# A change to a kernel

A Trainium2 kernel in Tile. Each change is traced through the code before it is run; then its result is given, and at the end why.

## The inputs

From the reference program:

~~~python
D_MODEL = 2048
BATCH = 1
SEQ = 512
DEPTH = 1
DEC_BATCH = 8
DEC_SEQ = 1
PAST_LEN = 4096
PAGE_SIZE = 128
HEAD_DIM = 64
D_MIX = D_MODEL
D_ATTN = D_MIX // 2
D_CONV = D_MIX - D_ATTN
N_HEADS = D_ATTN // HEAD_DIM
CONV_GROUPS = D_CONV // HEAD_DIM
CONV_WIDTH = 3
D_FF = 4 * D_MODEL
DILATED_CONFIGS = ((128, 1), (512, 4), (2048, 16))
ATTN_WINDOW = max(w for w, _ in DILATED_CONFIGS)
N_BUCKETS = 32
MAX_DISTANCE = 2048
Q_BLOCK = 128
EPS = 1e-6
ATTN_SCALE = HEAD_DIM ** -0.5
D_IN = 3 * D_ATTN + 3 * D_CONV
kernel_name = "hymba_dilated_swa_shortconv_decoder_step"
_drawn_inputs = setup_inputs
def setup_inputs(seed: int = 0) -> dict:
    key = jax.random.key(seed)
    ks = jax.random.split(key, 17)
    wb = min(ATTN_WINDOW, PAST_LEN)
    f32 = jnp.float32
    def nrm(k, shape, scale=1.0):
        return jax.random.normal(k, shape, f32) * scale
    return {
        "x_prompt": nrm(ks[0], (BATCH, SEQ, D_MODEL)),
        "x_sample": nrm(ks[1], (DEC_BATCH, DEC_SEQ, D_MODEL)),
        "state_attn_k": nrm(ks[2], (DEPTH, DEC_BATCH, wb, N_HEADS, HEAD_DIM)),
        "state_attn_v": nrm(ks[3], (DEPTH, DEC_BATCH, wb, N_HEADS, HEAD_DIM)),
        "state_conv": nrm(ks[4], (DEPTH, DEC_BATCH, CONV_WIDTH - 1, D_CONV)),
        "rel_bias": nrm(ks[5], (N_BUCKETS, N_HEADS), 0.5),
        "norm_mix": 1.0 + nrm(ks[6], (DEPTH, D_MODEL), 0.05),
        "w_in": nrm(ks[7], (DEPTH, D_MODEL, D_IN), D_MODEL ** -0.5),
        "q_norm": 1.0 + nrm(ks[8], (DEPTH, HEAD_DIM), 0.05),
        "k_norm": 1.0 + nrm(ks[9], (DEPTH, HEAD_DIM), 0.05),
        "conv_w": nrm(ks[10], (DEPTH, CONV_WIDTH, D_CONV), CONV_WIDTH ** -0.5),
        "attn_out_norm": 1.0 + nrm(ks[11], (DEPTH, D_ATTN), 0.05),
        "conv_out_norm": 1.0 + nrm(ks[12], (DEPTH, D_CONV), 0.05),
        "w_out": nrm(ks[13], (DEPTH, D_MIX, D_MODEL), D_MIX ** -0.5),
        "norm_mlp": 1.0 + nrm(ks[14], (DEPTH, D_MODEL), 0.05),
        "w_up": nrm(ks[15], (DEPTH, D_MODEL, D_FF), D_MODEL ** -0.5),
        "w_down": nrm(ks[16], (DEPTH, D_FF, D_MODEL), 0.8 * D_FF ** -0.5),
    }
def setup_inputs(seed=0):
    import zlib
    import numpy as np
    out = dict(_drawn_inputs(seed))
    spreads = {}
    factors = {}
    for name, (base, spread) in spreads.items():
        noise = np.random.default_rng([zlib.crc32(name.encode()), seed]).standard_normal(out[name].shape)
        drawn = base * np.exp(spread * noise) if base else spread * noise
        out[name] = __import__('jax').numpy.asarray(drawn.astype(out[name].dtype))
    for name, factor in factors.items():
        out[name] = (out[name] * factor).astype(out[name].dtype)
    return out
~~~

## The kernel

This version passes the check below.

~~~python
import math
from collections import deque
from functools import partial
from itertools import chain
from contextlib import ExitStack
import numpy as np
import concourse.bass as bass
import concourse.tile as tile
from concourse import mybir
from concourse._compat import with_exitstack
import concourse._compat as _compat
def _warn_once_fixed(msg, *args, **kwargs):
    kwargs.pop("level", None)
    pass
_compat.warn_once_per_call_stack = _warn_once_fixed
_compat.log.warn_once_per_call_stack = _warn_once_fixed
try:
    import concourse.bass as _b
    _b.log.warn_once_per_call_stack = _warn_once_fixed
except Exception:
    pass
F32 = mybir.dt.float32
F32R = mybir.dt.float32r
AF = mybir.ActivationFunctionType
OP = mybir.AluOpType
AX = mybir.AxisListType
D = 2048
SEQ = 512
NB = 8
TOK = SEQ + NB
HT = TOK // 2
H = 16
E = 64
DA = H * E
FF = 8192
WB = 2048
KT = D // 128
EPS = 1e-6
NEG = -1e30
N_BUCKETS = 32
CONFIGS = ((128, 1), (512, 4), (2048, 16))
LN_EXP_SET = 6
G0 = [128 - p for p in range(128)]
G1 = [512 - 4 * p for p in range(96)] + [0]
G2 = [2048 - 16 * p for p in range(96)]
GROUPS = ((1920, 1, 128), (1536, 4, 96), (0, 16, 96))
NP = (128, 97, 96)
GOFF = (0, 128, 225)
NKEY = 321
def _buckets(dist):
    n_exact = N_BUCKETS // 2
    dist = np.asarray(dist)
    large = n_exact + (np.log(np.maximum(dist, 1) / n_exact) / np.log(2048 / n_exact)
                       * (N_BUCKETS - n_exact)).astype(np.int32)
    large = np.minimum(large, N_BUCKETS - 1)
    return np.where(dist < n_exact, dist, large).astype(np.int32)
def _count(d):
    return sum(1 for w, s in CONFIGS if d >= 0 and d <= w and d % s == 0)
def _dist_constants(dists):
    oh = np.zeros((N_BUCKETS, len(dists)), np.float32)
    lc = np.full((len(dists),), NEG, np.float32)
    bk = _buckets(np.maximum(dists, 0))
    for i, d in enumerate(dists):
        n = _count(d)
        if n:
            oh[bk[i], i] = 1.0
            lc[i] = math.log(n)
    return oh, lc
@with_exitstack
def hymba_kernel(ctx, tc, xT, wi, wo, wu, wd, state_k, state_v, sconv, relb, relrep, ohp, lcp, ohd, lcd,
                 gains, qkg, convw, yT, okT, ovT, ocp, oks, ovs, ocs):
    nc = tc.nc
    V, S, P, T, SP = nc.vector, nc.scalar, nc.gpsimd, nc.tensor, nc.sync
    cst = ctx.enter_context(tc.tile_pool(name="cst", bufs=1))
    sl = ctx.enter_context(tc.tile_pool(name="sl", bufs=3))
    wk = ctx.enter_context(tc.tile_pool(name="wk", bufs=1))
    dr = ctx.enter_context(tc.tile_pool(name="dr", bufs=1, space=bass.MemoryType.DRAM))
    p1 = ctx.enter_context(tc.tile_pool(name="p1", bufs=2, space=bass.MemoryType.PSUM))
    p2_scope = ExitStack()
    p2 = p2_scope.enter_context(tc.tile_pool(name="p2", bufs=2, space=bass.MemoryType.PSUM))
    ctx.enter_context(tc.manual_schedule())
    S.add_instruction(mybir.InstLoadActFuncSet(name=nc.get_next_instruction_name(),
                                               act_func_set_id=LN_EXP_SET, ins=[], outs=[]))
    def wt(shape=(128, 2, HT), name="w"):
        return wk.tile(list(shape), F32, name=name, tag="w", bufs=16)
    def gt(shape, name="g"):
        return wk.tile(list(shape), F32, name=name, tag="g", bufs=4)
    def flat(t):
        return t.rearrange("p a b -> p (a b)")
    R0 = cst.tile([128, 2, 8, 2, HT], F32R, name="R0")
    R1 = cst.tile([128, 2, 8, 2, HT], F32R, name="R1")
    R2 = cst.tile([128, 2, 8, 2, HT], F32R, name="R2", tag="R2")
    R3 = cst.tile([128, 8, 2, HT], F32, name="R3", tag="R3")
    R0f, R1f, R2f = (r.rearrange("p a b c d -> p (a b c d)") for r in (R0, R1, R2))
    stream = []
    stream += [wi[0, 0], wi[8, 0], wi[0, 1], wi[8, 1]]
    for o in [t * 8 + j for j in range(8) for t in (0, 1, 2)][2:] + [t * 8 + j for j in range(8) for t in (3, 5, 4)]:
        stream += [wi[o, 0], wi[o, 1]]
    out_order = [k for i in range(8) for k in (i, i + 8)]
    stream += [wo[1, o] for o in range(16)] + [wo[0, o] for o in out_order]
    NS = len(stream)
    raws, his, los = {}, {}, {}
    pos = [0]
    LA = 2
    CL = (WB - 1) * DA // 16
    CC = CL // 23
    copies = [(src, dst, b, i) for b in range(NB) for src, dst in ((state_k, oks), (state_v, ovs)) for i in range(23)]
    copies = deque(copies)
    def copy_chunk():
        if copies:
            src, dst, b, i = copies.popleft()
            a = bass.AP(tensor=src.tensor, offset=src.offset + (b * WB + 1) * DA + i * CC, ap=[[CL, 16], [1, CC]])
            o = bass.AP(tensor=dst.tensor, offset=dst.offset + b * WB * DA + i * CC, ap=[[CL, 16], [1, CC]])
            SP.dma_start(o, a)
    def load(i):
        if i < NS and i not in raws:
            raws[i] = sl.tile([128, 8, 128], F32, name="raw", bufs=3)
            SP.dma_start(raws[i], stream[i])
    def split_part(i, h):
        S.activation(his[i][:, h], raws[i][:, h], AF.Copy)
        V.tensor_tensor(los[i][:, h], raws[i][:, h], his[i][:, h].bitcast(F32), OP.subtract)
    def split(i):
        if i < NS and i not in his:
            load(i)
            his[i] = sl.tile([128, 8, 128], F32R, name="whi")
            los[i] = sl.tile([128, 8, 128], F32R, name="wlo")
            split_part(i, slice(0, 8))
            del raws[i]
    def next_half():
        i = pos[0]
        pos[0] += 1
        split(i)
        split(i + 1)
        load(i + LA + 1)
        if i >= 12 and not 46 <= i < 96:
            copy_chunk()
            if i % 5 == 0:
                copy_chunk()
        return his.pop(i), los.pop(i)
    bg, bgn = deque(), deque()
    done = {"scores": 0}
    def advance(q):
        while q:
            try:
                next(q[0])
                return
            except StopIteration:
                q.popleft()
    def step():
        for e in bgn:
            e[0] -= 1
        if bgn and bgn[0][0] < 0 and done["scores"] >= bgn[0][1]:
            try:
                next(bgn[0][2])
            except StopIteration:
                bgn.popleft()
        advance(bg)
    def drain():
        while bg or bgn:
            step()
    def wait(n):
        for _ in range(n):
            yield
    def mm():
        return p1.tile([128, 2, 512], F32, name="mm", bufs=2)
    def wtile():
        return p2.tile([128, 512], F32, name="pw", bufs=2)
    def stile():
        return p2.tile([128, 512], F32, name="pS", bufs=2)
    def block(ps, wh, wl, k, xh, xl, start, stop, bgs=True):
        for n, (a, b) in enumerate(((wh, xh), (wh, xl), (wl, xh))):
            for t in range(2):
                T.matmul(ps[t][:, :HT] if isinstance(ps, tuple) else ps[:, t, :HT], a[:, k, :], b[:, t, :],
                         start=start and n == 0, stop=stop and n == 2)
                if bgs and (n, t) in ((1, 0), (2, 1)):
                    step()
        if bgs and k == 3:
            split(pos[0] + 1)
    g_all = cst.tile([128, 3, KT], F32, name="g_all")
    S.dma_start(g_all, gains)
    xt = {}
    def load_x(k):
        xt[k] = wt(name="xt")
        SP.dma_start(xt[k], xT[:, k])
    relt = cst.tile([32, H], F32, name="relt")
    S.dma_start(relt, relb)
    oh = gt([32, 640], name="oh")
    S.dma_start(oh, ohp)
    lc = gt([H, 640], name="lc")
    S.dma_start(lc, lcp)
    load_x(0)
    for i in range(2):
        raws[i] = sl.tile([128, 8, 128], F32, name="raw", bufs=3)
    for h in range(2):
        for i in range(2):
            SP.dma_start(raws[i][:, 4 * h:4 * h + 4], stream[i][:, 4 * h:4 * h + 4])
        load_x(1 + 2 * h)
        load_x(2 + 2 * h)
    load_x(5)
    load(2)
    load_x(6)
    load_x(7)
    qkgt = cst.tile([128, 2], F32, name="qkgt")
    cwt = cst.tile([128, 3, 8], F32, name="cwt")
    sct = cst.tile([128, 8, 2, NB], F32, name="sct")
    ident = cst.tile([128, 128], F32, name="ident")
    P.memset(ident, 1.0)
    P.affine_select(ident, ident, pattern=[[-1, 128]], compare_op=OP.is_equal, fill=0.0, base=0,
                    channel_multiplier=1)
    bd = cst.tile([128, 128], F32R, name="bd")
    V.memset(bd.bitcast(F32), 0.0)
    V.memset(bd[0:64, 0:64].bitcast(F32), 1.0 / E)
    V.memset(bd[64:128, 64:128].bitcast(F32), 1.0 / E)
    ones_d = cst.tile([128, 128], F32, name="ones_d")
    V.memset(ones_d, 1.0 / D)
    st = wtile()
    for _ in range(6):
        T.matmul(st[:, :128], ones_d, ones_d, start=True, stop=True)
    ones_a = cst.tile([128, 128], F32, name="ones_a")
    V.memset(ones_a, 1.0 / DA)
    sel = cst.tile([128, 64], F32, name="sel")
    V.memset(sel, 0.0)
    V.memset(sel[:, 31:32], 1.0)
    epst = cst.tile([128, 1], F32, name="epst")
    V.memset(epst, EPS)
    def rsqrt(out, st, tmp):
        S.activation(tmp, st, AF.Ln, bias=epst)
        S.activation(tmp, tmp, AF.Exp, scale=-0.5)
        V.scalar_tensor_tensor(out, st, EPS, tmp, op0=OP.add, op1=OP.mult)
        V.scalar_tensor_tensor(out, out, -0.5, tmp, op0=OP.mult, op1=OP.mult)
        V.scalar_tensor_tensor(out, out, 1.5, tmp, op0=OP.add, op1=OP.mult)
    def rstd_gen(out, accs, ones, lead=0):
        yield from wait(lead)
        for t in range(2):
            st = wtile()
            for i, acc in enumerate(accs):
                T.matmul(st[:, :HT], ones, acc[:, t, :], start=i == 0, stop=i == len(accs) - 1)
            tmp = wk.tile([128, HT], F32, name="h", bufs=4)
            rsqrt(out[:, t, :], st[:, :HT], tmp)
            yield
    def split_act(hi, lo, src, g):
        S.activation(hi, src, AF.Copy, scale=g)
        V.scalar_tensor_tensor(lo, src, g, hi.bitcast(F32), op0=OP.mult, op1=OP.subtract)
    def xg(k):
        r = R0 if k < 8 else R1
        return r[:, 0, k % 8], r[:, 1, k % 8]
    accs = [wt(name="acc") for _ in range(2)]
    ps0 = [mm(), mm()]
    def x_tile(k):
        if k + 8 < KT:
            load_x(k + 8)
        x = xt.pop(k)
        hi, lo = xg(k)
        split_act(hi, lo, x, g_all[:, 0, k:k + 1])
        acc = accs[k % 2]
        sq = acc if k < 2 else wt(name="sq")
        if k < 2:
            P.tensor_tensor(sq, x, x, OP.mult)
        else:
            S.activation(sq, x, AF.Square)
            V.tensor_tensor(acc, acc, sq, OP.add)
    scr_rr = dr.tile([H, 640], F32, name="scr_rr")
    scr_T = dr.tile([128, 8, 2, 512], F32, name="scr_T")
    scr_qkv = dr.tile([NB, 3, DA], F32, name="scr_qkv")
    in_scr = set()
    def toeplitz(j):
        in_scr.add(j)
        SP.dma_start(scr_T[:, j].rearrange("p h c -> h p c"),
                     bass.AP(tensor=scr_rr.tensor, offset=scr_rr.offset + 2 * j * 640 + 127,
                             ap=[[640, 2], [-1, 128], [1, 512]]))
    def load_T(j):
        assert j in in_scr
        TB[j] = gt([128, 2, 512], name="T")
        SP.dma_start(TB[j], scr_T[:, j])
    rr = gt([H, 640], name="rr")
    def bias_rows(t):
        st = wtile()
        T.matmul(st[:H, :320], relt, oh[:, t * 320:(t + 1) * 320], start=True, stop=True)
        V.tensor_tensor(rr[:, t * 320:(t + 1) * 320], st[:H, :320], lc[:, t * 320:(t + 1) * 320], OP.add)
    rstd = wt(name="rstd")
    for i in range(2):
        his[i] = sl.tile([128, 8, 128], F32R, name="whi")
        los[i] = sl.tile([128, 8, 128], F32R, name="wlo")
    his[3], los[3] = (R2f[:, i * 1024:(i + 1) * 1024].rearrange("p (k n) -> p k n", k=8) for i in range(2))
    x_tile(0)
    for i in range(2):
        split_part(i, slice(0, 4))
    x_tile(1)
    for k in range(KT):
        if k + 2 < KT:
            x_tile(k + 2)
        if k == 0:
            for i in range(2):
                split_part(i, slice(4, 8))
                del raws[i]
            load(3)
        elif k == 3:
            split(2)
            load(4)
            for t_, src in ((qkgt, qkg), (cwt, convw), (sct, sconv)):
                SP.dma_start(t_, src)
        elif k == 5:
            split_part(3, slice(0, 8))
            del raws[3]
            load(5)
            load(6)
        elif k in (7, 8):
            bias_rows(k - 7)
        elif k == 9:
            split(4)
            load(7)
        elif k == 11:
            SP.dma_start(scr_rr, rr)
        elif k == 12:
            split(5)
            toeplitz(0)
            toeplitz(1)
        hi, lo = xg(k)
        for i in range(2):
            wi_ = i + (2 if k >= 8 else 0)
            block(ps0[i], his[wi_], los[wi_], k % 8, hi, lo, k == 0, k == KT - 1, bgs=False)
    for _ in rstd_gen(rstd, accs, ones_d):
        pass
    for i in range(4):
        del his[i], los[i]
    pos[0] = 4
    V.tensor_scalar(qkgt[:, 0:1], qkgt[:, 0:1], E ** -0.5, None, op0=OP.mult)
    qh, ql, kh, kl = (R2f[:, i * TOK:(i + 1) * TOK] for i in range(4))
    pth = R2f[:, 2080:2080 + 2048].rearrange("p (s t) -> p s t", s=4)
    ptl = R2f[:, 4128:4128 + 2048].rearrange("p (s t) -> p s t", s=4)
    vv = R2f[:, 6176:6176 + 1024].rearrange("p (h s c e) -> p h s c e", h=2, s=4, c=2)
    def late(j, tb):
        if tb < 2 and j < 7:
            return flat(R3[:, 7])[:, 128 * tb:128 * tb + 256]
        if tb == 2 and j < 6:
            return flat(R3[:, 6])
        return wt((128, 512), name="lg")
    RAW, TB = {}, {}
    def norm_gen(j, raw, sq, gain, hi, lo, k_out):
        for t in range(2):
            st = wtile()
            for i in range(2):
                T.matmul(st[:, :HT], bd, sq[i][:, t, :], start=i == 0, stop=i == 1)
            yield from wait(3)
            r0 = wk.tile([128, HT], F32, name="h", bufs=4)
            S.activation(r0, st[:, :HT], AF.Ln, bias=epst)
            S.activation(r0, r0, AF.Exp, scale=-0.5)
            t1 = wk.tile([128, HT], F32, name="h", bufs=4)
            V.scalar_tensor_tensor(t1, st[:, :HT], EPS, r0, op0=OP.add, op1=OP.mult)
            V.scalar_tensor_tensor(raw[:, t, :], raw[:, t, :], gain, r0, op0=OP.mult, op1=OP.mult)
            V.scalar_tensor_tensor(t1, t1, -0.5, r0, op0=OP.mult, op1=OP.mult)
            V.scalar_tensor_tensor(raw[:, t, :], t1, 1.5, raw[:, t, :], op0=OP.add, op1=OP.mult)
            yield from wait(3)
        S.activation(hi, flat(raw), AF.Copy)
        V.tensor_tensor(lo, flat(raw), hi.bitcast(F32), OP.subtract)
        if k_out is not None:
            SP.dma_start(k_out, flat(raw)[:, :SEQ])
        done["norm", j] = done.get(("norm", j), 0) + 1
    def attn_gen(j):
        while done.get(("norm", j)) != 2:
            yield
        if j not in TB:
            load_T(j)
        yield from wait(1 if j else 10)
        st = wtile()
        for i in range(3):
            T.transpose(st[:NB, i * 128:(i + 1) * 128], flat(RAW[i, j])[:, SEQ:], ident)
        yield from wait(3)
        stg = wt((NB, 3, 128), name="stg")
        S.activation(stg.rearrange("p a b -> p (a b)"), st[:NB, :384], AF.Copy)
        SP.dma_start(scr_qkv[:, :, j * 128:(j + 1) * 128], stg)
        st = wtile()
        for s in range(4):
            T.transpose(st[:, s * 128:(s + 1) * 128], flat(RAW[2, j])[:, s * 128:(s + 1) * 128], ident)
        yield from wait(3)
        sv = st.rearrange("p (s h e) -> p h s e", s=4, h=2)
        S.activation(vv[:, :, :, 0], sv, AF.Copy)
        V.tensor_tensor(vv[:, :, :, 1], sv, vv[:, :, :, 0].bitcast(F32), OP.subtract)
        yield
        pt = {}
        def products(tbs):
            ss = [stile() for _ in range(2)]
            out, c = {}, 0
            for tb in tbs:
                w = (tb + 1) * 128
                q = slice(tb * 128, (tb + 1) * 128)
                for n, (a, b) in enumerate(((qh, kh), (qh, kl), (ql, kh))):
                    for hp in range(2):
                        r = slice(hp * E, (hp + 1) * E)
                        T.matmul(ss[hp][:, c:c + w], a[r, q], b[r, :w], start=n == 0, stop=n == 2,
                                 skip_group_check=True)
                        out[tb, hp] = ss[hp][:, c:c + w]
                c += w
            return out
        def score(hp, tb, s):
            w = (tb + 1) * 128
            lg = late(j, tb) if hp else wt((128, 512), name="lg")
            sm = wk.tile([128, 4], F32, name="sm", bufs=8)
            V.tensor_tensor_reduce(out=lg[:, :w], in0=s[:, :w], in1=TB[j][:, hp, 512 - w:], scale=1.0, scalar=-3e38,
                                   op0=OP.add, op1=OP.max, accum_out=sm[:, 0:1])
            V.tensor_scalar(sm[:, 1:2], sm[:, 0:1], -1.0, None, op0=OP.mult)
            S.activation(lg[:, :w], lg[:, :w], AF.Exp, bias=sm[:, 1:2], accum_out=sm[:, 2:3])
            pt[hp, tb] = lg, sm
        def norm_p(hp, tb):
            w = (tb + 1) * 128
            lg, sm = pt[hp, tb]
            V.reciprocal(sm[:, 3:4], sm[:, 2:3])
            V.tensor_scalar(lg[:, :w], lg[:, :w], sm[:, 3:4], None, op0=OP.mult)
        def trans(hp, tb):
            lg, sm = pt.pop((hp, tb))
            st = stile() if (hp, tb) in ((0, 3), (1, 0)) else wtile()
            for s in range(tb + 1):
                T.transpose(st[:, s * 128:(s + 1) * 128], lg[:, s * 128:(s + 1) * 128], ident)
            sv = st.rearrange("p (s t) -> p s t", s=4)[:, :tb + 1]
            q = slice(tb * 128, (tb + 1) * 128)
            S.activation(pth[:, :tb + 1, q], sv, AF.Copy)
            V.tensor_tensor(ptl[:, :tb + 1, q], sv, pth[:, :tb + 1, q].bitcast(F32), OP.subtract)
        def pv(hp):
            st = stile()
            for s in range(4):
                for n, b in enumerate((pth, ptl)):
                    T.matmul(st[:, s * 128:], vv[:, hp, s].rearrange("p c e -> p (c e)"), b[:, s, s * 128:],
                             start=s == 0 and n == 0, stop=s == 3 and n == 1, skip_group_check=True)
                yield
            r = slice(hp * E, (hp + 1) * E)
            o = flat(R3[:, j])[r, :SEQ]
            S.activation(o, st[:E, :], AF.Copy)
            V.tensor_tensor(o, st[E:, :], o, OP.add)
            yield
        for tb in range(4):
            if tb != 1:
                ss = products((0, 1) if tb == 0 else (tb,))
            for hp in range(2):
                score(hp, tb, ss[tb, hp])
            yield from wait(4)
            if tb == 3:
                done["scores"] = j + 1
            for hp in range(2):
                norm_p(hp, tb)
            yield from wait(4)
            if tb:
                trans(0, tb - 1)
            yield from wait(3)
        if j < 6:
            toeplitz(j + 2)
        trans(0, 3)
        yield from wait(5)
        yield from pv(0)
        for tb in range(4):
            trans(1, tb)
            yield from wait(4)
        yield from wait(2)
        yield from pv(1)
    def ev_qkv(t, j, ps):
        raw = wt(name="raw")
        RAW[t, j] = raw
        if isinstance(ps, tuple):
            for h in range(2):
                V.tensor_tensor(raw[:, h], ps[h][:, :HT], rstd[:, h], OP.mult)
        else:
            V.tensor_tensor(raw, ps[:, :, :HT], rstd, OP.mult)
        if t == 1 and j:
            load_T(j)
        if t < 2:
            sh, sl_ = (wk.tile([128, 2, HT], F32R, name="sq", tag=g_, bufs=n_) for g_, n_ in (("w", 16), ("g", 4)))
            S.activation(sh, raw, AF.Square)
            sq = wt(name="tmp")
            P.tensor_tensor(sq, raw, raw, OP.mult)
            P.tensor_tensor(sl_, sq, sh.bitcast(F32), OP.subtract)
            hi, lo = (qh, ql) if t == 0 else (kh, kl)
            bgn.append([24 if j else 30, j, norm_gen(j, raw, (sh, sl_), qkgt[:, t:t + 1], hi, lo, okT[:, j] if t else None)])
        else:
            SP.dma_start(ovT[:, j], flat(raw)[:, :SEQ])
            bg.append(attn_gen(j))
    def proj(ev, ps=None):
        ps = ps or mm()
        for h in range(2):
            wh, wl = next_half()
            for k in range(8):
                hi, lo = xg(8 * h + k)
                block(ps, wh, wl, k, hi, lo, h == 0 and k == 0, h == 1 and k == 7)
        ev(ps)
    ev_qkv(0, 0, ps0[0])
    ev_qkv(1, 0, ps0[1])
    for j in range(8):
        for t in range(3):
            if j or t == 2:
                proj(lambda ps: ev_qkv(t, j, ps), None if j else (stile(), wtile()))
    def dec_gen():
        yield from wait(20)
        new_k, new_v = scr_qkv[:, 1], scr_qkv[:, 2]
        for src, dst in ((new_k, oks), (new_v, ovs)):
            SP.dma_start(bass.AP(tensor=dst.tensor, offset=dst.offset + (WB - 1) * DA, ap=[[WB * DA, NB], [1, DA]]), src)
        tiles = {}
        def load_q(b):
            for i in range(2):
                tiles["q", b, i] = wt((128, 8, E), name="qb")
                SP.dma_start(tiles["q", b, i].rearrange("p h e -> p (h e)"),
                             bass.AP(tensor=scr_qkv.tensor, offset=scr_qkv.offset + b * 3 * DA + i * 512,
                                     ap=[[0, 128], [1, 512]]))
        def load_kv(src, new, kind, b, g):
            r0, dr_, n = GROUPS[g]
            t = gt([128, H, E], name="kv")
            tiles[kind, b, g] = t
            f = t.rearrange("p h e -> p (h e)")
            SP.dma_start(f[:n], bass.AP(tensor=src.tensor, offset=src.offset + (b * WB + r0) * DA,
                                        ap=[[dr_ * DA, n], [1, DA]]))
            if g == 1:
                SP.dma_start(f[96:97], new[b:b + 1])
        sc = wt((128, 3, 128), name="sc")
        items = [(b, g) for b in range(NB) for g in range(3)]
        def pre(n):
            if n < len(items):
                b, g = items[n]
                if g == 0:
                    load_q(b)
                load_kv(state_k, new_k, "k", b, g)
        pre(0)
        pre(1)
        yield from wait(12)
        for n in range(len(items) + 1):
            if n < len(items):
                b, g = items[n]
                t = tiles["k", b, g]
                for i in range(2):
                    V.tensor_tensor(t[:NP[g], 8 * i:8 * i + 8], t[:NP[g], 8 * i:8 * i + 8],
                                    tiles["q", b, i][:NP[g]], OP.mult)
            yield from wait(8)
            if n:
                b, g = items[n - 1]
                t = tiles.pop(("k", b, g))
                V.tensor_reduce(sc[:NP[g], g, b * H:(b + 1) * H], t[:NP[g]], axis=AX.X, op=OP.add)
            pre(n + 2)
            yield from wait(3)
        yield from wait(12)
        st = wtile()
        for g in range(3):
            T.transpose(st[:, GOFF[g]:GOFF[g] + NP[g]], sc[:NP[g], g, :], ident[:NP[g], :NP[g]])
        oh = gt([32, NKEY], name="oh")
        SP.dma_start(oh, ohd)
        lc = wt((128, NKEY), name="lc")
        SP.dma_start(lc, lcd)
        rp = wt((32, 128), name="rp")
        SP.dma_start(rp, relrep)
        yield from wait(12)
        sb = stile()
        T.matmul(sb[:, :NKEY], rp, oh, start=True, stop=True)
        yield from wait(2)
        V.tensor_tensor(lc, sb[:, :NKEY], lc, OP.add)
        sm = wk.tile([128, 4], F32, name="sm", bufs=8)
        lg = wt((128, NKEY), name="lg")
        V.tensor_tensor_reduce(out=lg, in0=st[:, :NKEY], in1=lc, scale=1.0, scalar=-3e38,
                               op0=OP.add, op1=OP.max, accum_out=sm[:, 0:1])
        V.tensor_scalar(sm[:, 1:2], sm[:, 0:1], -1.0, None, op0=OP.mult)
        S.activation(lg, lg, AF.Exp, bias=sm[:, 1:2], accum_out=sm[:, 2:3])
        yield from wait(2)
        yield from wait(2)
        V.reciprocal(sm[:, 3:4], sm[:, 2:3])
        V.tensor_scalar(lg, lg, sm[:, 3:4], None, op0=OP.mult)
        yield from wait(9)
        st = wtile()
        for g in range(3):
            T.transpose(st[:NP[g], g * 128:(g + 1) * 128], lg[:, GOFF[g]:GOFF[g] + NP[g]], ident)
        pT = wt((128, 3, 128), name="pT")
        yield from wait(2)
        for g in range(3):
            S.activation(pT[:NP[g], g, :], st[:NP[g], g * 128:(g + 1) * 128], AF.Copy)
        loaded = set()
        def prev(n):
            if n < len(items) and n not in loaded:
                loaded.add(n)
                load_kv(state_v, new_v, "v", *items[n])
        od = wtile()
        prev(0)
        prev(1)
        yield from wait(12)
        for n in range(len(items) + 1):
            if n < len(items):
                b, g = items[n]
                t = tiles["v", b, g]
                w = pT[:NP[g], g, b * H:(b + 1) * H]
                V.tensor_tensor(t[:NP[g]], t[:NP[g]], w[:, :, None].to_broadcast([NP[g], H, E]), OP.mult)
            yield from wait(6)
            if n and items[n - 1][1]:
                b, g = items[n - 1]
                a = tiles["v", b, 0]
                V.tensor_tensor(a[:NP[g]], a[:NP[g]], tiles.pop(("v", b, g))[:NP[g]], OP.add)
                if g == 2:
                    a = tiles.pop(("v", b, 0)).rearrange("p h e -> p (h e)")
                    yield from wait(10 if b < NB - 1 else 14)
                    for c in range(4):
                        T.matmul(od[32 * c:32 * c + 32, :256], sel[:, 31 - b:63 - b], a[:, 256 * c:256 * c + 256],
                                 start=b == 0, stop=b == NB - 1, skip_group_check=True)
                    prev(n + 2)
            prev(n + 2)
            yield from wait(3)
        os = wt((128, 256), name="os")
        S.activation(os, od[:, :256], AF.Copy)
        yield from wait(4)
        st = wtile()
        for f in range(2):
            T.transpose(st[:, f * 128:(f + 1) * 128], os[:, f * 128:(f + 1) * 128], ident)
        yield from wait(2)
        for f in range(2):
            S.activation(R3.rearrange("p (c f) a b -> p f c (a b)", f=2)[:, f, :, SEQ:],
                         st[:, f * 128:(f + 1) * 128].rearrange("p (c b) -> p c b", c=4)[:, :, :NB], AF.Copy)
    cp_o = cst.tile([128, 8, 2], F32, name="cp_o")
    cs_o = cst.tile([128, 8, 2, NB], F32, name="cs_o")
    CV = {}
    def ev_conv(t, j, ps):
        if t == 0:
            CV["v"] = wt(name="vc")
            V.tensor_tensor(CV["v"], ps[:, :, :HT], rstd, OP.mult)
        elif t == 1:
            gc = wt(name="gc")
            V.tensor_tensor(gc, ps[:, :, :HT], rstd, OP.mult)
            up = wt((128, TOK + 2), name="up")
            P.memset(up[:, 0:2], 0.0)
            V.tensor_tensor(up[:, 2:], flat(gc), flat(CV.pop("v")), OP.mult)
            y = wt(name="y")
            yf = flat(y)
            V.tensor_scalar(yf, up[:, 2:], cwt[:, 2, j:j + 1], None, op0=OP.mult)
            for i in (1, 0):
                V.scalar_tensor_tensor(yf[:, :SEQ], up[:, i:i + SEQ], cwt[:, i, j:j + 1], yf[:, :SEQ],
                                       op0=OP.mult, op1=OP.add)
                V.scalar_tensor_tensor(yf[:, SEQ:], sct[:, j, i, :], cwt[:, i, j:j + 1], yf[:, SEQ:],
                                       op0=OP.mult, op1=OP.add)
            P.tensor_copy(cp_o[:, j, :], up[:, SEQ:SEQ + 2])
            P.tensor_copy(cs_o[:, j, 0, :], sct[:, j, 1, :])
            P.tensor_copy(cs_o[:, j, 1, :], up[:, SEQ + 2:])
            CV["y"] = y
        else:
            c = wt(name="c")
            V.tensor_tensor(c, ps[:, :, :HT], rstd, OP.mult)
            V.tensor_tensor(c, c, CV.pop("y"), OP.mult)
            split_act(R2[:, 0, j], R2[:, 1, j], c, g_all[:, 1, 8 + j:9 + j])
            if j == 0:
                CV["acc"] = wt(name="acc_c")
                S.activation(CV["acc"], c, AF.Square)
            else:
                sq = wt(name="sq")
                S.activation(sq, c, AF.Square)
                V.tensor_tensor(CV["acc"], CV["acc"], sq, OP.add)
    bg.append(dec_gen())
    for j in range(8):
        for t in range(3):
            proj(lambda ps: ev_conv(t, j, ps))
    drain()
    S.dma_start(ocp, cp_o)
    S.dma_start(ocs, cs_o)
    X1 = {k: (gt([128, 2, 2, HT], name="x1") if k % 2 == 0 else None) for k in range(8)}
    def x1(k):
        return X1[k - k % 2][:, k % 2] if k < 8 else R3[:, k - 8]
    rstd_c = wt(name="rstd_c")
    rstd_a = wt(name="rstd_a")
    def o_gen():
        acc = wt(name="acc_a")
        for k in range(8):
            sq = wt(name="sq") if k else acc
            S.activation(sq, R3[:, k], AF.Square)
            if k:
                V.tensor_tensor(acc, acc, sq, OP.add)
            yield from wait(4)
        yield from rstd_gen(rstd_a, [acc], ones_a, 8)
        for k in range(8):
            V.tensor_tensor(R3[:, k], R3[:, k], rstd_a, OP.mult)
            split_act(R0[:, 0, k], R0[:, 1, k], R3[:, k], g_all[:, 1, k:k + 1])
            yield from wait(14)
    bg.append(rstd_gen(rstd_c, [CV["acc"]], ones_a, 11))
    bg.append(o_gen())
    for o in range(16):
        xr = wt(name="xr")
        SP.dma_start(xr, xT[:, o])
        ps = mm()
        wh, wl = next_half()
        for k in range(8):
            block(ps, wh, wl, k, R2[:, 0, k], R2[:, 1, k], k == 0, k == 7)
        tmp = wt(name="tmp")
        V.tensor_tensor(tmp, ps[:, :, :HT], rstd_c, OP.mult)
        if o == 15:
            drain()
        V.tensor_tensor(x1(o), tmp, xr, OP.add)
    OPS = ("B11", "T1", "T2", "B21", "T3", "B22", "T4")
    scr_x1 = dr.tile([128, KT, 2, HT], F32, name="scr_x1")
    scr_a = dr.tile([128, 8, 7, 4, HT], F32, name="scr_a")
    def slot(flat_ap, n, kts):
        size = 2 * kts * HT
        v = flat_ap[:, n * size:(n + 1) * size].rearrange("p (h k n) -> p h k n", h=2, k=kts)
        return v[:, 0], v[:, 1]
    def split2(hi, lo, src, eng=V):
        S.activation(hi, src, AF.Copy)
        eng.tensor_tensor(lo, src, hi.bitcast(F32), OP.subtract)
    XO = {"B11": slot(R1f, 0, 8), "T1": slot(R1f, 1, 8), "T2": slot(R2f, 0, 8), "B21": slot(R2f, 1, 8),
          "T3": slot(R0f, 0, 8), "B22": slot(R0f, 1, 8)}
    groups = []
    for i in range(32):
        groups.append(("up", i, 0, {(o, h): wu[2 * i + o, h] for o in range(2) for h in range(2)}))
    for c in range(8):
        for g in range(4):
            groups.append(("down", c, g, {(o, h): wd[c, g, o, h].rearrange("p r k n -> p (r k) n")
                                          for o in range(2) for h in range(2)}))
    NG = len(groups)
    Q = {}
    ADDED = (0, 1, 2, 3, 31, 32, 33)
    def q_load(gi, o, h):
        if gi >= NG:
            return
        src = groups[gi][3][o, h]
        if o == 0:
            t = sl.tile([128, 8, 128], F32, name="raw", bufs=3)
            Q[gi, o, h] = t
            SP.dma_start(t, src)
        elif gi < 2:
            Q[gi, o, h] = [wt((128, 4, 128), name="rw") for _ in range(2)]
            for i in range(2):
                SP.dma_start(Q[gi, o, h][i], src[:, 4 * i:4 * i + 4])
        else:
            t = gt([128, 8, 128], name="rg")
            Q[gi, o, h] = t
            SP.dma_start(t, src)
        if (o, h) == (1, 0) and gi in ADDED:
            a22 = groups[gi][3][1, 1]
            if gi < 2:
                for i in range(2):
                    P.dma_start(Q[gi, o, h][i], a22[:, 4 * i:4 * i + 4], accum_op=OP.add)
            else:
                P.dma_start(t, a22, accum_op=OP.add)
    def pieces(*qs):
        if any(isinstance(q, list) for q in qs):
            for i in range(2):
                yield tuple(q[i] if isinstance(q, list) else q[:, 4 * i:4 * i + 4] for q in qs)
        else:
            yield qs
    def q_sum(gi, i):
        out, a, b, op = SUMS[i]
        if gi < NG and not (i == 1 and gi in ADDED):
            for o_, a_, b_ in pieces(Q[gi, *out], Q[gi, *a], Q[gi, *b]):
                V.tensor_tensor(o_, a_, b_, op)
    SUMS = {1: ((1, 0), (1, 0), (1, 1), OP.add),
            2: ((0, 0), (1, 0), (0, 0), OP.subtract),
            3: ((1, 0), (1, 1), (0, 0), OP.subtract),
            4: ((0, 0), (0, 1), (0, 0), OP.subtract)}
    AQ = ((0, 0), (1, 0), (0, 0), (0, 1), (1, 0), (0, 0), (1, 1))
    WHL = {}
    def q_split_gen(n, halves=False):
        gi, pi = divmod(n, 7)
        if gi >= NG:
            return
        hi = sl.tile([128, 8, 128], F32R, name="whi")
        lo = sl.tile([128, 8, 128], F32R, name="wlo")
        WHL[n] = hi, lo
        ops = list(pieces(hi, lo, Q[gi, *AQ[pi]]))
        if halves:
            for h_, l_, q_ in ops:
                S.activation(h_, q_, AF.Copy)
            yield
            for h_, l_, q_ in ops:
                V.tensor_tensor(l_, q_, h_.bitcast(F32), OP.subtract)
        else:
            for o_ in ops:
                split2(*o_)
            yield
    def q_split(n):
        next(q_split_gen(n), None)
    def q_prep(n):
        gi, pi = divmod(n, 7)
        if pi == 0:
            for o, h in ((1, 0), (1, 1), (0, 0)):
                q_load(gi + 1, o, h)
        if pi == 4:
            q_load(gi + 1, 0, 1)
        if n:
            q_split(n + 2)
        if pi == 3:
            q_sum(gi + 1, 1)
        elif pi == 5:
            q_sum(gi + 1, 2)
        elif pi == 0:
            q_sum(gi, 3)
        elif pi == 1:
            q_sum(gi, 4)
    acc2 = wt(name="acc2")
    def pair_a(i):
        xa = x1(i)
        V.tensor_tensor(xa[:, 1], xa[:, 1], xa[:, 0], OP.subtract)
        yield
        split2(XO["B11"][0][:, i], XO["B11"][1][:, i], xa[:, 0])
        yield
        split2(XO["T1"][0][:, i], XO["T1"][1][:, i], xa[:, 1])
        yield
    def pair_b(i):
        xa, xb = x1(i), x1(i + 8)
        V.tensor_tensor(xa[:, 1], xb[:, 1], xa[:, 1], OP.subtract)
        yield
        split2(XO["T2"][0][:, i], XO["T2"][1][:, i], xa[:, 1])
        yield
        split2(XO["B21"][0][:, i], XO["B21"][1][:, i], xb[:, 0])
        V.tensor_tensor(xa[:, 0], xa[:, 1], xa[:, 0], OP.subtract)
        V.tensor_tensor(xa[:, 1], xb[:, 0], xa[:, 1], OP.subtract)
        yield
    def square_gen(n, x1t):
        sq = wt(name="sq") if n else acc2
        S.activation(sq, x1t, AF.Square)
        if n:
            V.tensor_tensor(acc2, acc2, sq, OP.add)
        yield
    def out_done(n, o, ps):
        late = q_split_gen(2, True) if n == 15 else iter(())
        next(late, None)
        x1t = wt(name="x1t")
        V.tensor_tensor(x1t, ps[:, :, :HT], x1(o), OP.add)
        SP.dma_start(scr_x1[:, o], x1t)
        S.activation(x1(o), x1t, AF.Copy, scale=g_all[:, 2, o:o + 1])
        next(late, None)
        bg.append(chain(wait(2), pair_b(o - 8) if n % 2 else pair_a(o)))
        if n >= 14:
            drain()
        if n == 15:
            bg.append(late_gen())
            bg.append(chain(wait(24), square_gen(n, x1t)))
        else:
            next(square_gen(n, x1t), None)
    for n, o in enumerate(out_order):
        ps = mm()
        wh, wl = next_half()
        if n == 11:
            for q in ((1, 0), (1, 1), (0, 0)):
                q_load(0, *q)
        elif n == 13:
            q_sum(0, 1)
            q_load(0, 0, 1)
        elif n == 14:
            q_split(0)
            q_sum(0, 2)
        elif n == 15:
            q_split(1)
        for k in range(8):
            block(ps, wh, wl, k, R0[:, 0, k], R0[:, 1, k], k == 0, k == 7)
        if n < 15:
            out_done(n, o, ps)
    last_ps = ps
    p2_scope.close()
    p3 = ctx.enter_context(tc.tile_pool(name="p3", bufs=2, space=bass.MemoryType.PSUM))
    def late_gen():
        xs = [X1[2 * i] for i in range(4)]
        for i in range(4):
            split2(XO["T3"][0][:, 2 * i:2 * i + 2], XO["T3"][1][:, 2 * i:2 * i + 2], xs[i][:, :, 0])
            yield from wait(5)
        for i in range(2):
            split2(XO["B22"][0][:, 4 * i:4 * i + 4], XO["B22"][1][:, 4 * i:4 * i + 4], R3[:, 4 * i:4 * i + 4, 1])
            yield from wait(10)
        t4 = cst.tile([128, 2, 8, HT], F32R, name="T4x", tag="R3")
        XO["T4"] = t4[:, 0], t4[:, 1]
        for i in range(4):
            split2(t4[:, 0, 2 * i:2 * i + 2], t4[:, 1, 2 * i:2 * i + 2], xs[i][:, :, 1])
            yield from wait(5)
    DO, free_slots = {}, deque()
    dslots = [slot(r, n, 4) for r in (R1f, R0f) for n in range(4)]
    RA = {}
    KEPT = ("B11", "B21", "T3", "B22")
    def a_load(c, names=OPS):
        RA.setdefault(c, {})
        if c and "B11" in names:
            t = cst.tile([128, 4, 4, HT], F32, name="ra", tag="R3")
            RA[c].update({name: [(0, 4, t[:, i])] for i, name in enumerate(KEPT)})
        for name in names:
            if name not in RA[c]:
                RA[c][name] = [(k, k + 2, wt((128, 2, HT), name="ra")) for k in (0, 2)]
            for k0, k1, v in RA[c][name]:
                SP.dma_start(v, scr_a[:, c, OPS.index(name), k0:k1])
    def put(c, name, src):
        s_ = free_slots.popleft()
        DO[c, name] = s_
        for k0, k1, v in src:
            if isinstance(s_, list):
                for i in range(2):
                    v_ = v if k1 - k0 == 2 else v[:, 2 * i:2 * i + 2]
                    if k0 <= 2 * i < k1:
                        split2(s_[0][i], s_[1][i], v_)
            else:
                split2(s_[0][:, k0:k1], s_[1][:, k0:k1], v)
    def op_gen(c):
        for i, name in enumerate(OPS):
            put(c, name, RA[c].pop(name))
            if c == 0:
                a_load(c, OPS[i + 3:i + 4])
            yield
    def op_view(s_):
        if isinstance(s_, list):
            return tuple((lambda kt, h=h: s_[h][kt // 2][:, kt % 2, :]) for h in range(2))
        return tuple((lambda kt, h=h: s_[h][:, kt, :]) for h in range(2))
    def product(n, ps, x, kts):
        wh, wl = WHL.pop(n)
        for k in range(8):
            r, kt = divmod(k, kts)
            for m, (a, b) in enumerate(((wh, x[0]), (wh, x[1]), (wl, x[0]))):
                T.matmul(ps[:, r, :HT], a[:, k, :], b(kt),
                         start=n % 7 in ((0, 1, 3) if kts == 8 else (0, 1)) and kt == 0 and m == 0,
                         stop=kt == kts - 1 and m == 2, skip_group_check=True)
                if m:
                    step()
    FIRST = 3
    rstd2 = wt(name="rstd2")
    relu, todo, A12 = deque(), deque(), {}
    def out_a(k, names, src):
        i = [OPS.index(name) for name in names]
        SP.dma_start(scr_a[:, k // 8, i[0]:i[-1] + 1:max(1, i[-1] - i[0]), k % 4], src)
    def square_out(t, k, n, late=False):
        if late:
            V.scalar_tensor_tensor(t, t, 0.0, rstd2, op0=OP.max, op1=OP.mult)
            relu.append(partial(square_out, t, k, n))
            return
        S.activation(t, t, AF.Square)
        if k % 8 < 4:
            A12[k] = t
            out_a(k, ("B11",), t[:, 0:1])
            todo.append((n + 7, partial(sum_t1, t, k)))
        else:
            out_a(k, ("B21", "B22"), t)
            if k >= 60:
                n += 14
            a = A12.pop(k - 4)
            t2 = wt(name="t2")
            todo.append((n + 1, partial(sum_t2, t2, a, t)))
            todo.append((n + 1, partial(sum_t3, a, t, k)))
            todo.append((n + 1, partial(sum_t4, t2, t, k)))
    def sum_t1(a, k):
        V.tensor_tensor(a[:, 0], a[:, 1], a[:, 0], OP.subtract)
        out_a(k, ("T1",), a[:, 0:1])
    def sum_t2(t2, a, b):
        V.tensor_tensor(t2[:, 0], b[:, 1], a[:, 0], OP.subtract)
    def sum_t3(a, b, k):
        V.tensor_tensor(a[:, 1], b[:, 1], a[:, 1], OP.subtract)
        out_a(k, ("T3",), a[:, 1:2])
    def sum_t4(t2, b, k):
        V.tensor_tensor(t2[:, 1], b[:, 0], t2[:, 0], OP.subtract)
        out_a(k, ("T2", "T4"), t2)
    acc = None
    gens = {}
    y_last = yT[:, KT - 4:].rearrange("p (r o) t n -> p r o t n", o=2)
    ACCT = (3, 10, 17, 24)
    LOADS = ((0, 3), (0, 6), (1, 2), (1, 5), (2, 1), (2, 4), (3, 0))
    for n in range(7 * NG):
        gi, pi = divmod(n, 7)
        kind, c, g, _ = groups[gi]
        if pi == 0:
            pa, pb = (p1, p3) if gi % 2 == 0 else (p3, p1)
            nm = {p1: "mm", p3: "mn"}
            A_ = pa.tile([128, 2, 512], F32, name=nm[pa], bufs=2)
            if kind == "up":
                cs = [wt(name="cs") for _ in range(2)]
        elif pi == 1:
            D_ = pb.tile([128, 2, 512], F32, name=nm[pb], bufs=2)
        elif pi == 3 and kind == "up":
            C_ = pa.tile([128, 2, 512], F32, name=nm[pa], bufs=2)
        ps = {0: A_, 1: None if pi < 1 else D_, 3: None if pi < 3 else C_}[{0: 0, 1: 1, 2: 0, 3: 3, 4: 0, 5: 1, 6: 0}[pi]]
        q_prep(n)
        if not 30 <= gi <= 32 and (n % 3 != 2 or 4 <= gi <= 10):
            copy_chunk()
        product(n, ps, op_view(XO[OPS[pi]] if kind == "up" else DO[c, OPS[pi]]), 8 if kind == "up" else 4)
        if kind == "up":
            v = ps[:, 0, :HT]
            if pi == 0:
                S.activation(cs[0][:, 0], v, AF.Copy)
                if gi == 0:
                    out_done(15, 15, last_ps)
            elif pi == 1:
                S.activation(cs[1][:, 1], v, AF.Copy)
            elif pi == 2:
                S.activation(cs[0][:, 1], v, AF.Copy)
            elif pi == 3:
                V.tensor_tensor(cs[0][:, 0], v, cs[0][:, 0], OP.add)
            elif pi == 4:
                V.tensor_tensor(cs[1][:, 1], v, cs[1][:, 1], OP.add)
            elif pi == 5:
                V.tensor_tensor(cs[0][:, 1], v, cs[0][:, 1], OP.add)
            else:
                S.activation(cs[1][:, 0], v, AF.Copy)
            if relu:
                relu.popleft()()
            if pi >= 5:
                t = cs[pi - 5]
                k = 2 * c + pi - 5
                if gi < FIRST:
                    todo.append((7 * FIRST - 2, partial(square_out, t, k, 7 * FIRST, True)))
                else:
                    V.scalar_tensor_tensor(t, t, 0.0, rstd2, op0=OP.max, op1=OP.mult)
                    relu.append(partial(square_out, t, k, n))
            if gi == 2 and pi == 4:
                st = p3.tile([128, 2, 512], F32, name="mn", bufs=2)
                for t in range(2):
                    T.matmul(st[:, t, :HT], ones_d, acc2[:, t, :], start=True, stop=True)
                for t in range(2):
                    rsqrt(rstd2[:, t], st[:, t, :HT], wk.tile([128, HT], F32, name="h", bufs=4))
        else:
            av = acc[:, 4 * g:4 * g + 4].rearrange("p (r o) t n -> p r o t n", o=2)
            o, t = ((0, 0), (1, 1), (0, 1), (0, 0), (1, 1), (0, 1), (1, 0))[pi]
            dst, v = av[:, :, o, t, :], ps[:, :, :HT]
            if pi == 0:
                C_ = pa.tile([128, 2, 512], F32, name=nm[pa], bufs=2)
                S.activation(C_[:, :, :HT], v, AF.Copy)
            if pi == 0:
                if relu:
                    relu.popleft()()
            else:
                for r in range(2) if n == 7 * NG - 1 else [slice(0, 2)]:
                    V.tensor_tensor(dst[:, r], v[:, r], dst[:, r], OP.add)
                    if gi == NG - 1 and pi > 2:
                        SP.dma_start(y_last[:, r, o, t], dst[:, r])
            if c == 7 and g < 3 and pi >= 5:
                for k in (4 * g + pi - 5, 4 * g + pi - 3):
                    SP.dma_start(yT[:, k], acc[:, k])
        if n == 31 * 7 + 3:
            acc = cst.tile([128, KT, 2, HT], F32, name="yacc", tag="R2")
        if n - 31 * 7 in ACCT:
            k = 4 * ACCT.index(n - 31 * 7)
            SP.dma_start(acc[:, k:k + 4], scr_x1[:, k:k + 4])
        for _ in range(2):
            if todo and todo[0][0] <= n and (_ == 0 or len(todo) > 6):
                todo.popleft()[1]()
        if kind == "up" and gi == 31:
            if pi < 2:
                free_slots.extend(dslots[2 * pi:2 * pi + 2])
            elif pi in (4, 5):
                free_slots.extend(dslots[2 * pi - 4:2 * pi - 2])
            if pi == 0:
                gens[0] = op_gen(0)
            if pi % 2 == 0:
                next(gens[0])
        elif kind == "down":
            if g == 3:
                free_slots.append(DO.pop((c, OPS[pi])))
            if gi == 32 and pi in (0, 2, 3):
                next(gens[0])
            if c == 0 and (g, pi) in ((0, 0), (1, 0)):
                free_slots.append([[wk.tile([128, 2, HT], F32R, name="wo", tag="w", bufs=16)
                                    for _ in range(2)] for _ in range(2)])
            if c and g == 0 and pi in (1, 4):
                next(gens[c])
            if c < 7:
                if (g, pi) in LOADS:
                    a_load(c + 1, (OPS[LOADS.index((g, pi))],))
                if g == 1 and pi == 0:
                    gens[c + 1] = op_gen(c + 1)
                if (g, pi) in ((1, 1), (1, 5), (2, 3), (3, 0), (3, 4)):
                    next(gens[c + 1])
        if gi == 30 and pi == 3:
            a_load(0, OPS[:3])
    while copies:
        copy_chunk()
def kernel(x_prompt, x_sample, state_attn_k, state_attn_v, state_conv, rel_bias,
           norm_mix, w_in, q_norm, k_norm, conv_w, attn_out_norm, conv_out_norm,
           w_out, norm_mlp, w_up, w_down):
    import concourse.bacc as _bacc
    import concourse.tile as _tile
    from concourse import mybir as _mybir
    from concourse.bass_utils import run_bass_kernel_spmd as _run
    A = lambda a: np.asarray(a)
    C = np.ascontiguousarray
    def cols(v):
        return A(v).reshape(-1, 128).T
    oh_p, lc_p = _dist_constants([511 - i for i in range(640)])
    oh_d, lc_d = _dist_constants(G0 + G1 + G2)
    x = np.concatenate([A(x_prompt).reshape(SEQ, D), A(x_sample).reshape(NB, D)], 0)
    rel = A(rel_bias)
    ins = {
        "xT": x.T.reshape(KT, 128, 2, HT).transpose(1, 0, 2, 3),
        "wi": A(w_in).reshape(2, 8, 128, 48, 128).transpose(3, 0, 2, 1, 4),
        "wo": A(w_out).reshape(2, 8, 128, 16, 128).transpose(0, 3, 2, 1, 4),
        "wu": A(w_up).reshape(2, 8, 128, 64, 128).transpose(3, 0, 2, 1, 4),
        "wd": A(w_down).reshape(8, 2, 4, 128, 4, 2, 2, 128).transpose(0, 4, 6, 1, 3, 5, 2, 7),
        "state_k": A(state_attn_k).reshape(NB, WB, DA),
        "state_v": A(state_attn_v).reshape(NB, WB, DA),
        "sconv": A(state_conv).reshape(NB, 2, 8, 128).transpose(3, 2, 1, 0),
        "relb": rel,
        "relrep": np.tile(rel, (1, NB)),
        "ohp": oh_p,
        "lcp": np.tile(lc_p, (H, 1)),
        "ohd": oh_d,
        "lcd": np.tile(lc_d, (128, 1)),
        "gains": np.stack([cols(norm_mix), np.concatenate([cols(attn_out_norm), cols(conv_out_norm)], 1),
                           cols(norm_mlp)], 1),
        "qkg": np.stack([np.tile(A(q_norm).reshape(E), 2), np.tile(A(k_norm).reshape(E), 2)], 1),
        "convw": A(conv_w).reshape(3, 8, 128).transpose(2, 0, 1),
    }
    outs = {
        "yT": (128, KT, 2, HT),
        "okT": (128, 8, SEQ),
        "ovT": (128, 8, SEQ),
        "ocp": (128, 8, 2),
        "oks": (NB, WB, DA),
        "ovs": (NB, WB, DA),
        "ocs": (128, 8, 2, NB),
    }
    nc = _bacc.Bacc("TRN2", target_bir_lowering=False, num_devices=1)
    arrays, args = {}, []
    for name, a in ins.items():
        a = C(a)
        arrays[name] = a
        args.append(nc.dram_tensor(name, a.shape, _mybir.dt.from_np(a.dtype), kind="ExternalInput").ap())
    for name, shape in outs.items():
        args.append(nc.dram_tensor(name, shape, _mybir.dt.float32, kind="ExternalOutput").ap())
    with _tile.TileContext(nc) as tc:
        hymba_kernel(tc, *args)
    r = _run(nc, [arrays], core_ids=[0]).results[0]
    y = r["yT"].reshape(128, KT, TOK).transpose(2, 1, 0).reshape(TOK, D)
    tok = lambda a: C(a.transpose(2, 1, 0).reshape(1, 1, SEQ, H, E))
    return (C(y[:SEQ]).reshape(1, SEQ, D), C(y[SEQ:]).reshape(NB, 1, D), tok(r["okT"]), tok(r["ovT"]),
            C(r["ocp"].transpose(2, 1, 0)).reshape(1, 1, 2, DA),
            r["oks"].reshape(1, NB, WB, H, E), r["ovs"].reshape(1, NB, WB, H, E),
            C(r["ocs"].transpose(3, 2, 1, 0)).reshape(1, NB, 2, DA))
~~~

## The check

Each version is built for the chip and then run in the instruction-level simulator with its race detector on. The run must end, and the outputs must be finite and agree with the reference within bounds. A version can fail by a data race, a semaphore race, a deadlock, NaN or inf, wrong values, a read of memory that it has not written, or a refusal by the build. The simulator fills memory that was never written with NaN and refuses most reads of bytes that still belong to an earlier tile. Tile gives a tile its slot at its first write; tiles of one tag take their slots in the order in which the code first writes them, while other ready work may be reordered; a deadlock over slots is found when the kernel is built. The race detector takes semaphore waits and drains, with what follows from them, as order. Queue order serves between TensorE's matmuls and transposes, except in the row-tile case below; on another engine it does not order a compute instruction's write after an earlier compute instruction's read, whatever the distance. It also counts as data races, when nothing orders them, two engines on one PSUM bank and 32-partition quadrant, reads included; two matmuls from different row tiles of one tiling mode into one bank and quadrant; and two Pool instructions in which different Q7 cores both read or both write the same 16 partitions, the cores being counted from each operand's start partition. A wait on an engine's compute instruction covers its earlier compute instructions. Most reads of SBUF or PSUM bytes last written under another tensor's name are refused, padding included.

## Change 1, to the kernel above

~~~diff
--- before.py
+++ after.py
@@ -731,7 +731,20 @@
                 yield tuple(q[i] if isinstance(q, list) else q[:, 4 * i:4 * i + 4] for q in qs)
         else:
             yield qs
+    FS = {}
+    def first_sums(i):
+        if i == 2:
+            t, a, b = gt([128, 8, 128], name="rg"), Q[0, 1, 0], Q[0, 0, 0]
+        else:
+            t, a, b = gt([128, 8, 128], name="rg"), Q[0, 1, 1], FS[2]
+        FS[i] = t
+        for o_, a_, b_ in pieces(t, a, b):
+            V.tensor_tensor(o_, a_, b_, OP.subtract)
     def q_sum(gi, i):
+        if gi == 0:
+            if i == 4:
+                V.tensor_tensor(Q[0, 0, 0], Q[0, 0, 1], FS[2], OP.subtract)
+            return
         out, a, b, op = SUMS[i]
         if gi < NG and not (i == 1 and gi in ADDED):
             for o_, a_, b_ in pieces(Q[gi, *out], Q[gi, *a], Q[gi, *b]):
@@ -749,7 +762,7 @@
         hi = sl.tile([128, 8, 128], F32R, name="whi")
         lo = sl.tile([128, 8, 128], F32R, name="wlo")
         WHL[n] = hi, lo
-        ops = list(pieces(hi, lo, Q[gi, *AQ[pi]]))
+        ops = list(pieces(hi, lo, FS.pop(n) if n in FS else Q[gi, *AQ[pi]]))
         if halves:
             for h_, l_, q_ in ops:
                 S.activation(h_, q_, AF.Copy)
@@ -777,7 +790,7 @@
             q_sum(gi + 1, 2)
         elif pi == 0:
             q_sum(gi, 3)
-        elif pi == 1:
+        elif pi == 1 and gi:
             q_sum(gi, 4)
     acc2 = wt(name="acc2")
     def pair_a(i):
@@ -823,17 +836,20 @@
     for n, o in enumerate(out_order):
         ps = mm()
         wh, wl = next_half()
-        if n == 11:
-            for q in ((1, 0), (1, 1), (0, 0)):
+        if n == 10:
+            for q in ((1, 0), (1, 1)):
                 q_load(0, *q)
+        elif n == 11:
+            q_load(0, 0, 0)
         elif n == 13:
-            q_sum(0, 1)
             q_load(0, 0, 1)
+            first_sums(2)
+            first_sums(4)
         elif n == 14:
             q_split(0)
-            q_sum(0, 2)
         elif n == 15:
             q_split(1)
+            q_sum(0, 4)
         for k in range(8):
             block(ps, wh, wl, k, R0[:, 0, k], R0[:, 1, k], k == 0, k == 7)
         if n < 15:
~~~

### Trace

1. The diff, hunk by hunk.
   - Hunk 1 adds `FS` and `first_sums(i)`. Each call takes a new `gt([128, 8, 128], name="rg")` tile (tag `g`, `bufs=4`) and writes it on VectorE from `Q[0, 1, 0]`/`Q[0, 0, 0]`, or from `Q[0, 1, 1]`/`FS[2]`. `q_sum` for `gi == 0` now does only sum 4, from `Q[0, 0, 1]` and `FS[2]` into `Q[0, 0, 0]`.
   - Hunk 2 lets `q_split_gen` take its source from `FS.pop(n)`.
   - Hunk 3 skips `q_sum(gi, 4)` at `pi == 1` when `gi` is 0.
   - Hunk 4 moves the loads of `(1,0)` and `(1,1)` to n=10, keeps `(0,0)` at n=11, calls `first_sums(2)` and `first_sums(4)` at n=13, and puts `q_sum(0, 4)` at n=15.

2. Is the arithmetic unchanged? The old group 0 ran SUMS 2 as (0,0) = (1,0) − (0,0), then SUMS 3 as (1,0) = (1,1) − (0,0), then SUMS 4 as (0,0) = (0,1) − (0,0). The new code has FS[2] = (1,0) − (0,0), FS[4] = (1,1) − FS[2], and (0,0) = (0,1) − FS[2]. `AQ` is `(0,0),(1,0),(0,0),(0,1),(1,0),(0,0),(1,1)`, so products 2 and 4 used the first two values and product 5 used the third. The values agree. The dropped `q_sum(0, 1)` did nothing, since 0 is in `ADDED` and the accumulating DMA makes that sum.

3. Does `FS.pop(n)` fire at the right n? `FS` has keys 2 and 4 only. `q_split(0)` and `q_split(1)` miss them and read `Q[0, 0, 0]` and `Q[0, 1, 0]`. Key 2 goes at `q_split_gen(2, True)`, inside `out_done(15, ...)` during global product 0. `q_sum(0, 4)` reads `FS[2]` earlier, at n=15, so no KeyError arises. Key 4 goes at `q_prep(2)`, which calls `q_split(4)`. The Python indices hold.

4. Is `Q[0, 0, 0]` overwritten too early at n=15? Its readers are `q_split(0)` at n=14 and the subtraction in `first_sums(2)` at n=13, both traced earlier. The ScalarE read in the split carries a tracked WAR dependency. Product 5's split comes later. This place is ordered.

5. Operand shapes in `first_sums`: `Q[0, 1, 0]` is a list of two [128, 4, 128] tiles, so `pieces` slices `t` and `b` into halves of 4. `t` is [128, 8, 128] float32 in SBUF, 4096 B per partition, while an X1 tile is 2·2·260·4 = 4160 B. The slot is large enough and VectorE may write it. Shape and dtype close.

6. Who holds the four slots of tag `g` at n=13? `X1 = {k: (gt([128, 2, 2, HT], name="x1") if k % 2 == 0 else None) for k in range(8)}` makes tiles for k = 0, 2, 4, 6, exactly four. They get their slots at first write, `V.tensor_tensor(x1(o), tmp, xr, OP.add)`, in the earlier out loop at o = 0, 2, 4, 6. From o=6 onward all four slots belong to X1. The earlier `T`, `kv`, `oh`, `sq` and `lc` tiles of that tag had to be released for this.

7. When is an X1 tile last accessed? `out_order` is 0, 8, 1, 9, ..., 7, 15. At n=14, o=7 uses `x1(7)` = `X1[6][:, 1]`, and at n=15 `pair_b(7)` uses it again. More important is `late_gen`, appended only in `out_done(15, ...)`. It has `xs = [X1[2 * i] for i in range(4)]`, reads `xs[i][:, :, 0]` for T3, and finally `xs[i][:, :, 1]` for T4. So X1[0], X1[2], X1[4] and X1[6] all stay live past the whole n loop, into group 0 of the MLP. None can be released by n=13.

8. Does the old code allocate from `g` in that span? `q_load` for `gi < 2` uses `wt((128, 4, 128), name="rw")` lists under tag `w`. It first calls `gt([128, 8, 128], name="rg")` for gi=2, reached from `q_prep(7)`. By then seven products have run, each with 8·2·2 = 32 matmuls with `m` nonzero when `kts` is 8: m ranges over 3 values, two of them nonzero, for 8 values of k, giving 16 calls of `step()`.

9. Correcting step 8: the count is 8·2 = 16 steps per product, 112 over group 0. `late_gen` waits 4·5 + 2·10 + 4·5 = 60 steps plus its own yields, so its T4 reads are traced before the gi=2 load. There the slot wait points backward in program order. That is the ordering the new code abandons.

10. Can `first_sums(2)` get a slot some other way? Its first write is `V.tensor_tensor(o_, a_, b_, OP.subtract)` at n=13, the fifth live tile of a four-slot tag. It must wait for X1[0] to be released, which needs `late_gen`'s `S.activation(hi, src, AF.Copy)` and `eng.tensor_tensor(lo, src, ...)` reads. The latter is on VectorE, behind the waiting subtraction on the same queue; `tc.manual_schedule()` keeps the written order. The Trainium skill's TensorE page describes reordering as TensorE's alone and VectorE as strict FIFO, so the later read cannot overtake. Product 2 needs FS[2] through `whi`/`wlo`. The cycle is: FS[2]'s write waits for X1[0]'s release, which waits for VectorE reads issued after FS[2]'s write. `first_sums(4)` would need a second slot, X1[2], in the same state.

11. Remaining place: the `rw` loads one iteration earlier, at n=10. They take four `w` slots sooner among 16, whose transient users `x1t` and `sq` turn over each iteration. Any delay there would sit beside the certain fault of step 10 and would not remove it. `(0,0)` and `(0,1)` still use the `raw` tag at their old iterations.

12. Weighing: values, keys and shapes hold, while the slot request at n=13 has no free slot and its release lies behind it on every schedule. A slot deadlock is found when the kernel is built, before any race or value could be seen. The forecast is a deadlock over tag `g`.

Verdict before the run: it deadlocks (chance of passing: 3 in 100).

### Result

The version deadlocked.

~~~text
DeadlockException: Deadlock detected!
Tile rg_9923 (needed by I-9924, InstTensorTensor from kernel.py::742) is waiting for a slot of tag 'g' of pool 'wk' (bufs=4); all of that tag's slots are held by x1_7948, x1_7949, x1_7950, x1_7951.
If the tiles on a line above must be live at the same time, raise bufs= for their tag or give some of them another tag.
  line 1119, in kernel: with _tile.TileContext(nc) as tc:
~~~

## Trying a fix

Step 10 found this fault. The message's rg_9923, needed by I-9924, is the tile of `first_sums(2)`; x1_7948 to x1_7951 are the four live X1 tiles that fill tag 'g' (bufs=4). The sums need slots elsewhere, in halves under tag `w`.

~~~diff
--- before.py
+++ after.py
@@ -735,7 +735,8 @@
     def first_sums(i):
         if i == 2:
-            t, a, b = gt([128, 8, 128], name="rg"), Q[0, 1, 0], Q[0, 0, 0]
+            a, b = Q[0, 1, 0], Q[0, 0, 0]
         else:
-            t, a, b = gt([128, 8, 128], name="rg"), Q[0, 1, 1], FS[2]
+            a, b = Q[0, 1, 1], FS[2]
+        t = [wt((128, 4, 128), name="fs") for _ in range(2)]
         FS[i] = t
         for o_, a_, b_ in pieces(t, a, b):
@@ -744,5 +745,6 @@
         if gi == 0:
             if i == 4:
-                V.tensor_tensor(Q[0, 0, 0], Q[0, 0, 1], FS[2], OP.subtract)
+                for o_, a_, b_ in pieces(Q[0, 0, 0], Q[0, 0, 1], FS[2]):
+                    V.tensor_tensor(o_, a_, b_, OP.subtract)
             return
         out, a, b, op = SUMS[i]
~~~

Each half takes 2048 of a slot's 2080 bytes. At n=13 tag `w` holds `acc2`, four `rw`, four `fs` and two transient tiles, 11 of 16; with group 1's `rw` and `cs` it stays near 13, and every release then lies earlier in program order. `pieces` already handles lists. The remaining risk is a missed holder of `w` or a fault hidden behind the deadlock. Chance of passing: 90 in 100.

The patched version passed the check.

The run confirms that the halves under tag `w` close the slot deadlock and that no second fault lay behind it; the live counts of 11 and near 13 it does not measure, and the patched version was not run on a chip. The slot size of 2080 bytes in the try is wrong: a slot takes the size of its tag's largest tile, and under tag `w` that is `up` with `TOK + 2` = 522 floats, or 2088 bytes before padding. A half of 2048 bytes fits either way. The patch cures the fault for the check. It keeps every part of the change and gives up four slots of `w`. Raising `bufs` of tag `g` is another place, its space untested.

## Why change 1 failed

The deciding rule comes from the check's description and the message: a tile needs a free slot of its tag at its first write, and the build finds a deadlock over slots. Before the change, sums 2 to 4 of group 0 were written in place in `Q` tiles. The first `rg` load came at `q_prep(7)`, by which time `late_gen` had issued its last reads of `X1`.

On a chip. The build stops while the instructions are being ordered, so no program exists and nothing reaches a chip.

The trace in hindsight. The forecast before the first run was right, by the right cause; steps 6, 7 and 10 decided it.

Step 8 is false: "8·2·2 = 32 matmuls with `m` nonzero". The count is 8·2 = 16, as step 9 corrects.

Step 9 is false in "60 steps plus its own yields": the waits are all of its yields, 20 + 20 + 20 = 60. Its 112 is right for the whole of group 0, but `late_gen` is appended after product 0, so only the 6·16 = 96 steps of products 1 to 6 serve it. As 60 is below 96, the conclusion about the first `rg` load stands.

The pass settles the doubt of step 11 over the earlier `rw` loads, which the patched version keeps.

To carry over. When an in-place result becomes a new tile, list the live tiles of its tag at that first write, and find where each one's last reader is issued, including readers in generators that are queued later.
